# A change to a kernel

A Trainium2 kernel in Tile. Each change is traced through the code before it is run; then its result is given, and at the end why.

## The inputs

From the reference program:

~~~python
D_MODEL = 1024
BATCH = 1
SEQ = 512
DEPTH = 1
HEAD_DIM = 64
NSA_HEADS = 8
NSA_KV_GROUPS = 2
NSA_GROUP = NSA_HEADS // NSA_KV_GROUPS
NSA_WIDTH = NSA_HEADS * HEAD_DIM
NSA_KV_WIDTH = NSA_KV_GROUPS * HEAD_DIM
CMP_BLOCK = 32
CMP_STRIDE = 16
CMP_SPAN = CMP_BLOCK // CMP_STRIDE
CMP_HIDDEN = 256
SLC_BLOCK = 64
SLC_RATIO = SLC_BLOCK // CMP_STRIDE
SLC_TOPK = 16
OVERLAP_W = (1, 2, 2, 2, 1)
WINDOW = 512
WIN_QBLOCK = 128
REL_BUCKETS = 32
REL_MAX_DIST = 128
RWKV_HEADS = 8
RWKV_WIDTH = RWKV_HEADS * HEAD_DIM
LORA_W = 64
LORA_A = 64
LORA_G = 128
GN_EPS = 64e-5
D_FF = 2816
CONV_WIDTH = 3
RMS_EPS = 1e-6
NEG_INF = -1e30
FORCE = 1e9
RWKV_SIZES = (RWKV_WIDTH, RWKV_WIDTH, RWKV_WIDTH, LORA_W, LORA_A, LORA_G)
RWKV_IN_WIDTH = sum(RWKV_SIZES)
RWKV_SPLITS = tuple(np.cumsum(RWKV_SIZES)[:-1].tolist())
IN_WIDTH = sum(IN_SIZES)
IN_SPLITS = tuple(np.cumsum(IN_SIZES)[:-1].tolist())
kernel_name = 'hybrid_nsa_rwkv7_convffn'
~~~

## The kernel

This version passes the check below. Parts that the changes do not touch are left out, as marked.

~~~python
import functools
import itertools
import math
from contextlib import ExitStack
import numpy as np
import concourse.bass as bass
import concourse.tile as tile
from concourse import mybir
from concourse._compat import with_exitstack
F32 = mybir.dt.float32
F32R = mybir.dt.float32r
I32 = mybir.dt.int32
# ... lines 13 to 15 left out
PSUM = bass.MemoryType.PSUM
DRAM = bass.MemoryType.DRAM
S = 512
D = 1024
NT = S // 128
KT = D // 128
DH = 64
H = 8
NH2 = H // 2
C = 64
NCH = S // C
# ... lines 27 to 30 left out
NEG = -1e30
# ... lines 32 to 43 left out
    _n += _cnt
NROWS = _n
NR0 = ROWS["ffn_norm_g"][0]
DBG = {}
def consts_array():
    p = np.arange(128)
    q = np.arange(128)
    ident = np.eye(128)
# ... lines 52 to 58 stand in the diff
        m = np.maximum(n, 1).astype(np.float32)
        ratio = np.log(m / np.float32(16)) / np.float32(math.log(8.0))
        large = np.minimum(16 + (ratio * np.float32(16)).astype(np.int32), 31)
        return np.where(n < 16, n, large)
    dist = 255 - np.arange(384)
    oh = np.zeros((33, dist.size), np.float32)
    ok = dist >= 0
    oh[bucket(np.maximum(dist, 0)), np.arange(dist.size)] = ok
# ... lines 67 to 69 left out
def hybrid_block(ctx: ExitStack, tc: tile.TileContext, A: dict, out: bass.AP):
    nc = tc.nc
    v, sc, te = nc.vector, nc.scalar, nc.tensor
# ... lines 73 to 78 left out
    cp = ctx.enter_context(tc.tile_pool(name="const", bufs=1))
    ps = ctx.enter_context(tc.tile_pool(name="psum", bufs=1, space=PSUM))
    hp = ctx.enter_context(tc.tile_pool(name="hT", bufs=1))
    dp = ctx.enter_context(tc.tile_pool(name="dram", bufs=1, space=DRAM))
    wp = ctx.enter_context(tc.tile_pool(name="w", bufs=1))
    def pool(name, side="left"):
        cm = tc.tile_pool(name=name, bufs=1, side=side)
# ... lines 86 to 88 left out
    def bank(tag, bufs, shape=(128, 512)):
        return ps.tile(list(shape), F32, name="ps_" + tag, tag=tag, bufs=bufs)
    def mmb():
        return bank("mm", 4)
    def pa():
        return bank("a", 2)
    def pb():
        return bank("b", 2)
    def mm(o, l, r, start, stop):
        te.matmul(o, lhsT=l, rhs=r, start=start, stop=stop)
    def mm_on(o, l, r, stop):
        te.matmul(o, lhsT=l, rhs=r, start=False, stop=stop, skip_group_check=True)
    def act(o, i, f=AF.Copy, **kw):
        sc.activation(o, i, f, **kw)
    def tt(o, a, b, op):
        v.tensor_tensor(o, a, b, op=op)
    def ts(o, a, s1, s2, op0=ALU.mult, op1=ALU.add):
# ... lines 106 to 109 left out
    def stt(o, a, s, b, op0=ALU.mult, op1=ALU.add):
        v.scalar_tensor_tensor(o, a, s, b, op0=op0, op1=op1)
    kc = cp.tile([128, 416], F32, name="kc")
    ident, mask, ones, cmask = kc[:, 0:128], kc[:, 128:256], kc[:, 256:384], kc[:, 384:416]
    prm = cp.tile([128, NROWS], F32, name="prm")
    cw = cp.tile([128, 4, 2 * NF], F32, name="cw")
    xp_cm, xp = pool("x")
    xt = xp.tile([128, NT, D], F32, name="xt")
    eps1 = xp.tile([128, 1], F32, name="eps1")
    v.memset(eps1, 1e-6)
    one = xp.tile([128, 1], F32, name="one")
# ... lines 121 to 125 left out
    for t in range(NT):
        nc.sync.dma_start(xt[:, t], x_in[128 * t:128 * t + 128])
    nc.gpsimd.affine_select(ident, warm, pattern=[[-1, 128]], compare_op=ALU.is_equal, fill=0.0, base=0,
# ... lines 129 to 131 left out
    for name in ("rwkv_mu", "rwkv_w0", "rwkv_a0", "rwkv_k_k", "rwkv_k_a", "rwkv_r_k", "rwkv_ln_g", "rwkv_ln_b"):
        r0, n = ROWS[name]
        src = A[name]
        if name == "rwkv_r_k":
            src = src.rearrange("l h d -> l (h d)")
        nc.gpsimd.dma_start(pra[r0:r0 + n], src[0].rearrange("(r p) -> r p", p=128))
    ang = cp.tile([128, 8], F32, name="ang")
# ... lines 139 to 144 left out
    def rstd(ap, n, eps=1e-6, tag=""):
        p, w = ap.shape
        m, y = (cp.tile([128, 32], F32, name=k, tag=k + tag, bufs=2)[0:p, 0:w] for k in ("rs_m", "rs_y"))
        ts(m, ap, 1.0 / n, eps)
        ts(ap.bitcast(I32), m.bitcast(I32), -0.5, float(0x5f3759df))
        for i in range(3):
            tt(y, ap, ap, ALU.mult)
            stt(y, y, -0.5, m, ALU.mult, ALU.mult)
            stt(ap, y, 1.5, ap, ALU.add, ALU.mult)
    def square_sums(ss, h, xt, t, hf):
        cs = slice(512 * hf, 512 * hf + 512)
        act(h[:, cs], xt[:, t, cs], AF.Square, accum_out=ss[:, t, hf:hf + 1])
    def pair_transposes(gcols, hh, hl, hs, pair):
        cs = slice(256 * pair, 256 * pair + 256)
        pts = [pa(), pa(), pb(), pb()]
        def part(k):
            return pts[k % 4][:, 256 * (k // 4):256 * (k // 4) + 256]
        for j in range(4):
            for k in (j, j + 4):
                for i in range(2):
                    te.transpose(part(k)[:, 128 * i:128 * i + 128], hs[2 * pair + i][:, 128 * k:128 * k + 128], ident)
        for k in range(KT):
            act(hh[:, k, cs], part(k), AF.Copy, scale=gcols[:, k:k + 1])
            stt(hl[:, k, cs], part(k), gcols[:, k:k + 1], hh[:, k, cs].bitcast(F32), ALU.mult, ALU.subtract)
    def norm_tiles(pool_):
        return (cp.tile([128, NT, 2], F32, name="ss", tag="ss"),
                [pool_.tile([128, D], F32, name="h", tag="h", bufs=NT) for _ in range(NT)])
    hh = hp.tile([128, KT, S], F32R, name="hh", tag="hh")
    hl = hp.tile([128, KT, S], F32R, name="hl", tag="hl")
# ... lines 174 to 176 left out
    def weight_tiles():
        def cols(w, o, kt=KT, eng=v):
            return w[:, o:o + 128], kt, 128, eng
        def rows(w, o, n, kt=KT, eng=v):
# ... lines 181 to 191 left out
        yield from rows(w_in, O_Q, 512, eng=[v, pool_, ("spare", pool_), v])
        yield cols(w_in, O_VC)
        yield from rows(w_in, O_KS, 256, eng=[v, ("spare", v)])
        for m in range(NGA):
            yield cols(w_in, O_GA + 128 * m)
        yield from rows(w_in, O_KW, 280, eng=pool_)
# ... lines 198 to 256 left out
    def wload():
# ... lines 258 to 261 left out
        else:
            src, kt, n, eng = nxt
# ... lines 264 to 288 left out
    def wsplit_():
        if loads:
# ... lines 291 to 303 left out
            else:
                hi = wp.tile([128, kt, n], F32R, name="whi", tag="whi", bufs=2)
# ... lines 306 to 309 left out
                lo = wp.tile([128, kt, n], F32R, name="wlo", tag="wlo", bufs=2)
            ahead.append((hi, lo))
            behind.append(lambda: eng.tensor_tensor(lo, raw, hi.bitcast(F32), op=ALU.subtract))
# ... lines 313 to 318 left out
    def split_high():
        wload()
        raw, kt, n, eng = loads.pop(0)
        hi = wp.tile([128, kt, n], F32R, name="whi", tag="whi", bufs=2)
        act(hi, raw)
        def low():
            lo = wp.tile([128, kt, n], F32R, name="wlo", tag="wlo", bufs=2)
            eng.tensor_tensor(lo, raw, hi.bitcast(F32), op=ALU.subtract)
# ... lines 327 to 341 left out
    ssx = xp.tile([128, NT], F32, name="ssx")
# ... lines 343 to 346 left out
    def rstd1(r):
        m, y, z = (xp.tile([128, 1], F32, name=k, tag=k, bufs=2) for k in ("rx_m", "rx_y", "rx_z"))
        act(y, r, AF.Sqrt, scale=1.0 / D, bias=eps1)
        ts(m, r, -0.5 / D, -0.5e-6)
        v.reciprocal(y, y)
        stt(z, y, m, y, ALU.mult, ALU.mult)
        stt(r, z, 1.5, y, ALU.add, ALU.mult)
    omm = cp.tile([128, 14], F32, name="omm")
    w0h, kah, a0h, oma = (cp.tile([128, 4], F32, name=k) for k in ("w0h", "kah", "a0h", "oma"))
    with tc.manual_schedule(engines={getattr(mybir.EngineType, e) for e in ("PE", "Activation", "DVE", "Pool")}):
        pts = [mmb() if k < 4 else pa() if k < 6 else pb() for k in range(KT)]
        for i in range(NWARM):
            mm(pts[7][:, 384:512], warm, warm, True, True)
        hi = wp.tile([128, KT, 128], F32R, name="whi", tag="whi", bufs=2)
        lo = wp.tile([128, KT, 128], F32R, name="wlo", tag="wlo", bufs=2)
        raw = loads.pop(0)[0]
        def turn(t, k):
            te.transpose(pts[k][:, 128 * t:128 * t + 128], hs[t][:, 128 * k:128 * k + 128], ident)
        for t in range(NT):
# ... lines 366 to 368 left out
            cut = (0, 128, D) if t == NT - 1 else (0, D)
            for c0, c1 in zip(cut, cut[1:]):
                ts(hs[t][:, c0:c1], xt[:, t, c0:c1], r, None)
            if t < NT - 1:
                for k in range(KT - t // 2):
                    turn(t, k)
            if t == 1:
                pt = pts[7][:, 384:512]
                te.transpose(pt[:, 0:8], pr0, ident[0:8, 0:8])
                te.transpose(pt[:, 8:8 + NR0], pra, ident[0:NR0, 0:NR0])
# ... lines 379 to 383 left out
        for i in (slice(0, 4), slice(4, 8)):
            nc.gpsimd.tensor_tensor(lo[:, i], raw[:, i], hi[:, i].bitcast(F32), op=ALU.subtract)
        late.append(nc.gpsimd.tensor_copy)
        wsplit()
        for k in range(KT):
            for t in range(NT - 1 - k // 7, NT):
                turn(t, k)
            act(hh[:, k], pts[k], AF.Copy, scale=ang[:, k:k + 1])
            stt(hl[:, k], pts[k], ang[:, k:k + 1], hh[:, k].bitcast(F32), ALU.mult, ALU.subtract)
# ... lines 393 to 396 left out
        p0 = mmb()
# ... lines 398 to 406 left out
    def run(g):
        while True:
            try:
                next(g)
            except StopIteration as e:
                return e.value
    def dense_fm_g(xh, xl, kt=KT):
        hi, lo = wnext(kt, 128)
        p = mmb()
# ... lines 416 to 423 left out
    def dense_fm(xh, xl, kt=KT):
        return run(dense_fm_g(xh, xl, kt))
    gp_cm, gp = pool("tb", "right")
    ab_cm, abp = pool("ab", "right")
    rp_cm, rp = pool("rwkv", "right")
    mp_cm, mp = pool("mixl")
    tp_cm, tp = pool("rtmp")
    AR = mp.tile([128, NH2, NCH, 2, C], F32, name="AR", tag="AR")
    AB = abp.tile([128, NCH, NH2, 2, 128], F32, name="AB")
    BKT = rp.tile([128, NCH, NH2, 2, DH], F32, name="BKT")
# ... lines 434 to 441 stand in the diff
    def t2(name, bufs=1, tag=None, dt=F32):
        return tp.tile([128, S], dt, name=name, tag=tag or name, bufs=bufs)
    wa, xw = t2("wa", tag="tv"), t2("xw", tag="vx")
    ws, xsh, xsl = (tp.tile([128, 2, S], F32R, name=k) for k in ("ws", "xsh", "xsl"))
    sc.dma_start(wa[0:64], A["rwkv_w2"][0])
    sc.dma_start(wa[64:128], A["rwkv_a2"][0])
    nc.sync.dma_start(g2, A["rwkv_g2"][0])
# ... lines 449 to 451 left out
    def shift_mix(p, m, dst):
        mu = col("rwkv_mu", m)
        act(dst, p, AF.Copy, scale=omm[:, m:m + 1])
        return lambda: stt(dst[:, 1:], p[:, :-1], mu, dst[:, 1:])
    def chunks(ap):
        return ap.rearrange("p (c t) -> p c t", t=C)
    def load_late():
        for name, (r0, n) in ROWS.items():
            if r0 >= NR0:
                r0 -= NR0
                src = A[name]
                if name.startswith("cmp_pe"):
                    src = src.rearrange("l a d -> l (a d)")
                if n == 1:
                    nc.gpsimd.dma_start(prb[r0:r0 + 1, 0:64], src)
                    nc.gpsimd.dma_start(prb[r0:r0 + 1, 64:128], src)
                else:
                    nc.gpsimd.dma_start(prb[r0:r0 + n], src[0].rearrange("(r p) -> r p", p=128))
# ... lines 470 to 473 left out
    qg8 = cp.tile([128, 1], F32, name="qg8")
    def late_params():
        pt, pu = pa(), pa()
        te.transpose(pt[:, 0:NROWS - NR0], prb, ident[0:NROWS - NR0, 0:NROWS - NR0])
        te.transpose(pu[:, 0:88], cr[:, 0], ident[0:88, 0:88])
        te.transpose(pu[:, 88:176], cr[:, 1], ident[0:88, 0:88])
# ... lines 480 to 484 left out
    def products():
        hi, lo = ahead.pop(0)
        o = mmb()
# ... lines 488 to 502 left out
    def ones_column(q):
        L[q]["ep"] = tp.tile([128, NCH, C + 1], F32, name="ep", tag="ep")
        v.memset(L[q]["ep"][:, :, 0:1], 1.0)
    def head_parts(x):
        hi, lo = (t2(k, dt=F32R) for k in ("xhi", "xlo"))
        act(hi, x)
        return hi, lo, lambda: tt(lo, x, hi.bitcast(F32), ALU.subtract)
    def head_sums(hi, lo):
        o = pa()
# ... lines 512 to 514 left out
    def low_rank(p):
        cs = slice(128 * p, 128 * p + 128)
        z = pa(), pb()
        for r in range(2):
            mm(z[r], ws[:, r, cs], xsh[:, r], True, False)
            mm(z[r], ws[:, r, cs], xsl[:, r], False, True)
        return z
    def rows_of(r):
        return slice(64 * r, 64 * r + 64), slice(64 - 64 * r, 128 - 64 * r)
    def stacked_weights():
        for r in range(2):
            i, o = rows_of(r)
            act(ws[i, r], wa[i])
            tt(ws[o, r], wa[i], ws[i, r].bitcast(F32), ALU.subtract)
    def stacked_tokens():
        for r in range(2):
# ... lines 531 to 533 left out
            for q in (i, o):
                tt(xsl[q, r], xw[i], xsh[i, r].bitcast(F32), ALU.subtract)
    def values_tok(p):
        pt = pb()
        for i in range(4):
            te.transpose(pt[:, 128 * i:128 * i + 128], L[p]["vx"][:, 128 * i:128 * i + 128], ident)
# ... lines 540 to 545 left out
    def gram(p):
        bh = L[p]["bh"]
        pt = [pb(), pa()]
        for c in range(NCH):
            for r in range(2):
                rs = slice(64 * r, 64 * r + 64)
                te.transpose(pt[r][:, 64 * c:64 * c + 64], bh[rs, c, r:r + 2].rearrange("p a t -> p (a t)"),
                             ident[rs, rs])
        banks = [[mmb(), mmb()], [mmb() if p < NH2 - 1 else pb(), pa()]]
        for c0, b in zip(range(0, NCH, 4), banks):
            for i in range(4):
                for r in range(2):
                    rs = slice(64 * r, 64 * r + 64)
                    mm(b[r][:, 128 * i:128 * i + 128], bh[rs, c0 + i, r:r + 2].rearrange("p a t -> p (a t)"),
                       AR[rs, p, c0 + i].rearrange("p a t -> p (a t)"), True, True)
        def turned():
            for r in range(2):
                act(BKT[:, :, p, r, :], pt[r].rearrange("p (c j) -> p c j", c=NCH))
        def masked():
            for c0, b in zip(range(0, NCH, 4), banks):
                for r in range(2):
                    tt(AB[:, c0:c0 + 4, p, r, :], b[r].rearrange("p (c t) -> p c t", c=4),
                       mask[:, None, :].to_broadcast([128, 4, 128]), ALU.mult)
                    yield
        return turned, masked()
    with tc.manual_schedule(engines={getattr(mybir.EngineType, e) for e in ("PE", "Activation", "DVE", "Pool")}):
# ... lines 572 to 587 left out
        mixed = shift_mix(o, 13, sg)
        mixed()
        act(sg, sg, AF.Tanh, scale=0.5)
        ts(sg, sg, 0.25, 0.25)
        for q in range(NH2 + 1):
# ... lines 593 to 623 left out
            act(cl, z[0], AF.Tanh, scale=0.5, bias=w0h[:, q:q + 1])
            aa = t2("aa")
            act(aa, z[1], AF.Tanh, scale=0.5, bias=a0h[:, q:q + 1])
# ... lines 627 to 630 left out
            act(kk, kx, AF.Square, scale=col("rwkv_k_k", q))
            v.tensor_tensor_scan(out=cl, data0=scanm.rearrange("p c t -> p (c t)"), data1=cl, initial=0.0,
                                 op0=ALU.mult, op1=ALU.add)
# ... lines 634 to 636 left out
            act(ep[:, :, 1:], chunks(cl), AF.Exp)
# ... lines 638 to 644 left out
            act(rn, rn, AF.Exp, scale=-0.5)
# ... lines 646 to 656 left out
            stt(kk, kx, col("rwkv_k_k", q), rn, ALU.mult, ALU.mult)
            mixed()
            pi = t2("pi")
            act(pi, cl, AF.Exp, scale=-1.0)
# ... lines 661 to 663 left out
            stt(AR[:, q, :, 1, :], chunks(rx), 1.0, ep[:, :, 1:], ALU.mult, ALU.mult)
            stt(AR[:, q, :, 0, :], chunks(kk), -1.0, ep[:, :, 0:C], ALU.mult, ALU.mult)
            next(masked, None)
            stt(kk, aa, 1.0, kk, ALU.add, ALU.mult)
            if q < NH2 - 1:
                ones_column(q + 1)
            bh = L[q]["bh"] = tp.tile([128, NCH, 3, C], F32, name="bh", tag="bh")
            stt(bh[:, :, 0, :], chunks(kk), 0.5, chunks(pi), ALU.mult, ALU.mult)
# ... lines 672 to 677 left out
            stt(kx, kx, 1.0, aa, ALU.mult, ALU.mult)
            stt(bh[:, :, 1, :], chunks(kx), 1.0, chunks(pi), ALU.mult, ALU.mult)
            tv = t2("tv")
            stt(tv, rx, col("rwkv_r_k", q), kx, ALU.mult, ALU.mult)
# ... lines 682 to 699 left out
    m2_cm, m2 = pool("mix2")
    sg_cm, sgp = pool("sig")
    spare = sgp.tile([128, 2, 1024], F32R, name="spare", tag="sg0")
    sg1 = sgp.tile([128, 4, S], F32, name="sg1", tag="sg1")
# ... lines 704 to 714 left out
    for k in range(31):
# ... lines 716 to 718 left out
        stt(tmv, Nn[:, k + 1:, k:k + 1].to_broadcast([128, m, n]), 1.0,
            Tn[:, k:k + 1, 0:n].to_broadcast([128, m, n]), ALU.mult, ALU.mult)
        stt(Tn[:, k + 1:, 0:n], tmv, 1.0, Tn[:, k + 1:, 0:n], ALU.mult, ALU.add)
    def dense_tok_g(n, xh, xl, kt=KT, halves=False, ends=False):
        banks = [mmb() for _ in range(NT)]
        step = 1024 // n
        tiles = [list(range(k0, min(k0 + step, kt))) for k0 in range(0, kt, step)]
        def split_end(parts):
            qs = slice(128 * NT - 128, 128 * NT)
            banks.append(pb())
            for c0, o in ((0, banks[NT - 1][:, 0:256]), (256, banks[NT][:, 0:256])):
                cs = slice(c0, c0 + 256)
                for part in range(2):
                    for ks, w in parts:
                        for i, k in enumerate(ks):
                            mm(o, xh[:, k, qs], w[part][:, i, cs], c0 > 0 and part == 0 and k == parts[0][0][0],
                               part == 1 and k == kt - 1)
                            if part == 0:
                                mm(o, xl[:, k, qs], w[0][:, i, cs], False, False)
        def passes(parts, ts_):
            for part in range(2):
                for ks, w in parts:
                    for i, k in enumerate(ks):
                        for t in ts_:
                            qs = slice(128 * t, 128 * t + 128)
                            if part == 0:
                                mm(banks[t][:, 0:n], xh[:, k, qs], w[0][:, i], k == 0, False)
                                mm(banks[t][:, 0:n], xl[:, k, qs], w[0][:, i], False, False)
                            else:
                                mm(banks[t][:, 0:n], xh[:, k, qs], w[1][:, i], False, k == kt - 1)
                    if len(ts_) > 1:
                        yield
        for j, ks in enumerate(tiles[:-2]):
            parts = [(ks, wnext(len(ks), n))]
            for ts_ in ([range(2), range(2, NT)] if halves and j == 0 else [range(NT)]):
                yield from passes(parts, ts_)
        last = [(ks, wnext(len(ks), n)) for ks in tiles[-2:]]
        for t in range(NT):
            if ends and t == NT - 1:
# ... lines 758 to 760 left out
            if t < NT - 1:
                yield
        return banks
    def dense_tok(*a, **kw):
        return run(dense_tok_g(*a, **kw))
    QK = m2.tile([128, 4096], F32, name="QK", tag="QK")
    qn = QK[:, 0:2048].rearrange("p (t c) -> p t c", t=NT)
    kn = QK[:, 2048:3072].rearrange("p (t b c) -> p t b c", t=NT, b=2)
    Dc = QK[:, 3072:4096].rearrange("p (a g t) -> p a g t", a=2, g=2)
    vt = m2.tile([128, NT, 2, 128], F32, name="vt")
# ... lines 771 to 777 stand in the diff
        for g in range(2):
            for r in range(2):
                act(Dc[64 * r:64 * r + 64, a, g, :], p[64 * g:64 * g + 64, r::2])
    windows(0, kcp)
    urgent.append(1)
    bq = dense_tok(512, hh, hl, halves=True)
    for t in range(NT):
        act(qn[:, t], bq[t])
        for h in range(H):
# ... lines 787 to 790 left out
    nc.gpsimd.memset(rbx[32:33], NEG)
    sc.dma_start(rbx[0:32], A["rel_bias"])
    sc.dma_start(oh, A["onehot"])
    pt = pa()
# ... lines 795 to 797 left out
    for i in range(2):
        vb = QK[64 * i:64 * i + 8, 2560:2752]
        act(vb, pt[64 * i:64 * i + 8, 0:192])
        sc.dma_start(vd.rearrange("h (i m) -> h i m", m=385)[:, :, 192 * i:192 * i + 192],
                     vb[:, None, :].to_broadcast([8, 16, 192]))
    def kv_proj(b, n):
        bkv = yield from dense_tok_g(n, hh, hl)
        for t in range(NT):
# ... lines 806 to 809 left out
            if b == 1:
                act(gts[:, t], bkv[t][:, 256:280], AF.Tanh, scale=0.5)
        if b == 1:
            norm_keys(1)
    def norm_keys(b):
        rstd(kss[:, b].rearrange("p t h -> p (t h)"), DH)
        for t in range(NT):
            nc.gpsimd.tensor_tensor(heads(kn[:, t, b]), heads(kn[:, t, b]),
                                    kss[:, b, t, :, None].to_broadcast([128, 2, DH]), op=ALU.mult)
    run(kv_proj(0, 256))
    sg0 = sgp.tile([128, 4, S], F32, name="sg0", tag="sg0")
# ... lines 821 to 829 left out
    def half(g, b):
        return slice(64 * g + 32 * b, 64 * g + 32 * b + 32)
    def below(q0):
        ptr = [pa(), pb()]
# ... lines 834 to 842 left out
    def left(q0):
        ptr = [pa(), pb()]
# ... lines 845 to 855 left out
    with tc.manual_schedule(engines={mybir.EngineType.PE, mybir.EngineType.Pool, mybir.EngineType.SP}):
        for m in range(NGA):
            act(siga[m], dense_fm(hh, hl), AF.Tanh, scale=0.5)
# ... lines 859 to 867 left out
        for t in range(NT):
            nc.gpsimd.tensor_tensor(heads(qn[:, t]), heads(qn[:, t]), qss[:, t, :, None].to_broadcast([128, 8, DH]),
# ... lines 870 to 874 left out
    kg = col("k_norm_g")
    vcb = kc[:, 128:384].rearrange("p (b d) -> p b d", d=DH)
    def compress():
        Rk = [[w.rearrange("p (j g n) -> p j g n", j=8, g=2) for w in ws]
              for ws in ((sg0[:, 1], sg0[:, 3]), (sg0[:, 2], sg1[:, 0]))]
        for a, s_ in enumerate("kv"):
# ... lines 881 to 883 left out
            for g in range(2):
                dv = Dc[:, a, g].rearrange("p (n j) -> p j n", j=8)
                for jh in range(2):
                    tt(Rk[a][jh][:, :, g, 0:31], dv[:, :, jh:31 + jh],
                       prm[:, r0 + 8 * jh:r0 + 8 * jh + 8, None].to_broadcast([128, 8, 31]), ALU.add)
# ... lines 889 to 892 left out
        kcs = cp.tile([32, 2], F32, name="kcs")
        yield
        hx = mmb()[:, 0:256]
# ... lines 896 to 908 left out
        act(hid, hid, AF.Tanh, scale=math.sqrt(2.0 / math.pi))
        stt(hid, hid, 1.0, hx, ALU.add, ALU.mult)
        yield
        pt = mmb()
        for m in range(2):
            te.transpose(pt[:, 128 * m:128 * m + 128], hid[:, 128 * m:128 * m + 128], ident)
        act(hidT.rearrange("p m a n -> p (m a n)"), pt[:, 0:256])
        yield
        kc_ps = mmb()
# ... lines 918 to 920 left out
        nc.gpsimd.memset(vcb, 0.0)
        for g in range(2):
            for e in range(2):
                bs = slice(64 * g + 32 * e, 64 * g + 32 * e + 32)
                for m in range(2):
                    mm(kc_ps[bs, 128:192], hidT[:, m, 1, 32 * g:32 * g + 32], cw2[:, 1, m], m == 0, m == 1)
        for g in range(2):
            for e in range(2):
                bs = slice(64 * g + 32 * e, 64 * g + 32 * e + 32)
                act(vcb[bs, 2 * g + e], kc_ps[bs, 128:192], AF.Copy, scale=0.5)
        for g in range(2):
            act(kcd[:, g, 0], kc_ps[0:32, 64 * g:64 * g + 64], AF.Copy, scale=0.5)
            act(kcd[:, g, 1], kcd[:, g, 0], AF.Square, accum_out=kcs[:, g:g + 1])
        rstd(kcs, DH)
        for g in range(2):
            ts(kcd[:, g, 1], kcd[:, g, 0], kcs[:, g:g + 1], None)
            ts(kcd[:, g, 0], kcd[:, g, 0], kcs[:, g:g + 1], None)
        yield
        pt = mmb()
# ... lines 940 to 947 stand in the diff
        v.tensor_reduce(n1, Ys, axis=AX.X, op=ALU.add)
        ts(n1, n1, -1.0 / DH, None)
        tt(Ys, Ys, bc, ALU.add)
        sq = tp.tile([128, H, DH], F32, name="sq", tag="o", bufs=2)
        act(sq, Ys, AF.Square)
        v.tensor_reduce(n1, sq, axis=AX.X, op=ALU.add)
        rstd(n1, DH, 64e-5, "g")
        tt(Ys, Ys, bc, ALU.mult)
        yield
        qs = slice(C * c0, C * c0 + 128)
        pt = pa()
        gg = pb()
        o = tp.tile([128, NH2, 128], F32, name="o", tag="o", bufs=2)
        for p in range(NH2):
            ps_ = slice(128 * p, 128 * p + 128)
            te.transpose(pt[:, ps_], Ys[:, 2 * p:2 * p + 2].rearrange("p h d -> p (h d)"), ident)
            mm(gg[:, ps_], g2[:, ps_], sg[:, qs], True, True)
        for p in range(NH2):
            act(o[:, p], pt[:, 128 * p:128 * p + 128], AF.Identity, scale=col("rwkv_ln_g", p),
                bias=col("rwkv_ln_b", p))
        tt(o, o, BO[:, :, qs], ALU.add)
        tt(BO[:, :, qs], o, gg.rearrange("p (a t) -> p a t", a=NH2), ALU.mult)
    def fill_chain():
# ... lines 971 to 976 left out
        ts(gts, gts, 0.25, 0.25)
        yield
        for m in range(NGA, KT):
            next(cp_, None)
            act(siga[m], (yield from dense_fm_g(hh, hl)), AF.Tanh, scale=0.5)
            yield
        assert next(cp_, 0) == 0
        for m in range(NGB):
            act(tb[m], (yield from dense_fm_g(hh, hl)), AF.Tanh, scale=0.5)
            yield
# ... lines 987 to 1003 stand in the diff
    def x_own(c, X, ps_=range(NH2)):
        for p in ps_:
            for r in range(2):
                o = hsl(1 - r)
                mm(X[hsl(r), 64 * p:64 * p + 64], AB[o, c, p, r, 0:64], UV[o, c, p, r, :], p == 0,
                   c == 0 and p == NH2 - 1)
    with tc.manual_schedule(engines={mybir.EngineType.PE, mybir.EngineType.SP}):
# ... lines 1011 to 1014 left out
        for c in range(NCH):
            Y = pa()
# ... lines 1017 to 1023 left out
            Xs = tp.tile([128, NH2, DH], F32, name="Xs", tag="Xs", bufs=2)
# ... lines 1025 to 1027 left out
            if c < NCH - 1:
                X = pb()
            for p in range(NH2):
                for r in range(2):
                    mm(U[hsl(r), 64 * p:64 * p + 64], AB[hsl(r), c, p, r, 0:64], Xs[hsl(r), p], True, True)
                if c < NCH - 1:
# ... lines 1034 to 1037 left out
            if c < NCH - 1:
                Mp = pa()
# ... lines 1040 to 1042 left out
                M1 = tp.tile([128, NH2, DH], F32, name="M", tag="M", bufs=2)
                mpv = Mp[:, 0:256].rearrange("p (a d) -> p a d", d=DH)
                pc = PC[:, :, c:c + 1].to_broadcast([128, NH2, DH])
                if M0 is None:
                    tt(M1, mpv, pc, ALU.mult)
                else:
                    tt(M1, M0, mpv, ALU.add)
                    tt(M1, M1, pc, ALU.mult)
# ... lines 1051 to 1054 left out
            if c % 2 == 0:
                Ys = tp.tile([128, H, DH], F32, name="Ys", tag="Ys", bufs=2)
            for r in range(2):
                act(Ys[hsl(c % 2), r::2, :], Y[hsl(1 - r), 0:256].rearrange("p (h d) -> p h d", d=DH))
            if c % 2 == 1:
                gn = group_norm(c - 1, Ys)
                if c < NCH - 1:
                    next(gn)
            M0 = M1
# ... lines 1064 to 1071 stand in the diff
            next(fill, None)
            if gn is not None and c % 2 == 0:
                run(gn)
                gn = None
    close(rp_cm)
    qk_cm, qk = pool("qk", "right")
    qst = qk.tile([128, H, S], F32R, name="qst")
    KH = qk.tile([128, 2, 2, S], F32R, name="KH")
    KL = qk.tile([128, 2, 2, S], F32R, name="KL")
    def queries(p):
        pt = pa()
        for t in range(NT):
            te.transpose(pt[:, 128 * t:128 * t + 128], qn[:, t, 128 * p:128 * p + 128], ident)
        for r in range(2):
            i, o = slice(64 * r, 64 * r + 64), slice(64 - 64 * r, 128 - 64 * r)
            act(qst[i, 2 * p + r], pt[i], AF.Copy, scale=qg8[i])
            stt(qst[o, 2 * p + r], pt[i], qg8[i], qst[i, 2 * p + r].bitcast(F32), ALU.mult, ALU.subtract)
    def keys(b):
        pt = pb()
        for t in range(NT):
            te.transpose(pt[:, 128 * t:128 * t + 128], kn[:, t, b], ident)
        for g in range(2):
            i = slice(64 * g, 64 * g + 64)
            act(KH[i, b, g], pt[i], AF.Copy, scale=kg[i])
            stt(KL[i, b, g], pt[i], kg[i], KH[i, b, g].bitcast(F32), ALU.mult, ALU.subtract)
        for g in range(2):
            i, o = slice(64 * g, 64 * g + 64), slice(64 - 64 * g, 128 - 64 * g)
# ... lines 1099 to 1103 left out
    def ob_parts(t, behind=None):
        qs = slice(128 * t, 128 * t + 128)
        act(obT[:, 0, :, qs], BO[:, :, qs])
        low = v.tensor_tensor(obT[:, 1, :, qs], BO[:, :, qs], obT[:, 0, :, qs].bitcast(F32), op=ALU.subtract)
# ... lines 1108 to 1110 left out
    with tc.manual_schedule(engines=KTS):
        obT = mp.tile([128, 2, NH2, S], F32R, name="obT", tag="AR")
# ... lines 1113 to 1115 left out
        for t in range(NT - 1):
            ob_parts(t)
        next(fill, None)
        queries(1)
        keys(1)
        next(fill, None)
        queries(2)
        next(fill, None)
# ... lines 1124 to 1143 stand in the diff
        hi, lo = wnext(kt, 128)
        p = db[nd[0] % 2]
        nd[0] += 1
        for k in range(kt):
            mm(p, hi[:, k], xh[:, k], k == 0, False)
            yield
            mm(p, hi[:, k], xl[:, k], False, False)
            yield
# ... lines 1152 to 1156 left out
    def fillers():
        for m in range(KT):
            if m + NGB < KT:
                act(tb[m + NGB], (yield from dense_steps(hh, hl, KT)), AF.Tanh, scale=0.5)
                yield
            stt(tb[m], tb[m], 1.0, (yield from dense_steps(obT[:, 0], obT[:, 1], NH2)), ALU.add, ALU.mult)
# ... lines 1163 to 1167 left out
    oaT = m2.tile([128, 2, NH2, S], F32R, name="oaT", tag="QK")
    ev = [0]
    Ps, PTk, maxima = {}, {}, []
    PTs = hp.tile([128, 8, S], F32, name="PTs", tag="hh")
    Pb = [at.tile([128, 4 * S], F32, name="P0"), gp.tile([128, 4 * S], F32, name="P1", tag="BO")]
    P23 = hp.tile([128, 2, 4 * S], F32, name="P23", tag="hl")
    Pb += [P23[:, 0], P23[:, 1]]
    def evac(pt):
        PT = PTs[:, ev[0] % 8]
        if ev[0] % 2 == 0 or ev[0] in (3, 15, 27):
            act(PT, pt)
        else:
            v.tensor_copy(PT, pt)
# ... lines 1181 to 1218 stand in the diff
        N = 128 * (qt + 1)
        R = 4 * len(bs)
        P = Pb[units.index(u) % 4][:, 0:R * N].rearrange("p (r n) -> p r n", n=N)
        nm = at.tile([128, 8], F32, name="nm", tag="nm", bufs=2)
        sm = at.tile([128, 8], F32, name="sm", tag="sm", bufs=2)
        per = 4 // (qt + 1)
        nb = R // per
        both = len(bs)
        for i0 in range(0, R, per):
            sp = pa()
            rows = []
            for x in range(0, per, both):
                j = (i0 + x) // both
                h, o = 4 * g + j, sp[:, N * x:N * (x + both)]
                mm(o, qst[:, h, qs], KH[:, bs[0]:bs[-1] + 1, g, 0:N], True, False)
                mm(o, qst[:, h, qs], KL[:, bs[0]:bs[-1] + 1, g, 0:N], False, True)
                rows += [(4 * y + j, h, o[:, N * y:N * y + N]) for y in range(both)]
            for i, h, o in rows:
                maxima.append(v.tensor_tensor_reduce(
                    out=P[:, i], in0=o, in1=BT[:, h, 384 - 128 * qt:512],
                    scale=-1.0, scalar=-NEG, op0=ALU.add, op1=ALU.min, accum_out=nm[:, i:i + 1]))
                act(P[:, i], P[:, i], AF.Exp, scale=-1.0, bias=nm[:, i:i + 1], accum_out=sm[:, i:i + 1])
# ... lines 1241 to 1246 left out
    def scale(u):
        qt, g, bs = u
# ... lines 1249 to 1251 left out
        for x, b in enumerate(bs):
            tt(sm[:, 4 * x:4 * x + 4], sm[:, 4 * x:4 * x + 4], gts[:, qt, 12 * g + 1 + b:12 * g + 12:3], ALU.mult)
        for i in range(R):
            if i % 2 if u in quarters else i % 4 == 3:
                act(P[:, i], P[:, i], AF.Copy, scale=sm[:, i:i + 1])
# ... lines 1257 to 1263 left out
    def quarter_values(u):
        qt, g, bs = u
        N = 128 * (qt + 1)
        Ps.pop(u)
        if not Oq:
            Oq.extend([Ob, tb3, pb(), pb()])
        T = quarters[u].rearrange("p (b a r n) -> p b r a n", b=2, a=2, n=N)
        def out(i, r):
            return Oq[i][64 * r:64 * r + 64, 64 * g:64 * g + 64].rearrange("p (a n) -> p a n", a=2)
        for b in bs:
            for j in range(N // 32):
                for r in range(2):
                    for i in range(4):
# ... lines 1277 to 1287 stand in the diff
                ov = Oq[i][:, 0:128].rearrange("p (a n) -> p a n", n=32)
                act(oaT[:, 0, :, qs], ov)
                tt(oaT[:, 1, :, qs], ov, oaT[:, 0, :, qs].bitcast(F32), ALU.subtract)
    def turns(u):
        qt, g, bs = u
        P, _ = Ps.pop(u)
        PTk[u] = []
        for x in range(len(bs)):
            for k in range(qt + 1):
                j = len(PTk[u])
                pt = pb() if j < 2 else tb3 if j == 2 else Ob if u == units[0] else db[nd[0] % 2]
                for i in range(4):
                    te.transpose(pt[:, 128 * i:128 * i + 128], P[:, 4 * x + i, 128 * k:128 * k + 128], ident)
                PTk[u].append((bs[x], k, evac(pt)))
    def values(u):
        qt, g, bs = u
        qs = slice(128 * qt, 128 * qt + 128)
        O = Ob[:, 256 * g:256 * g + 256]
        PT = PTk.pop(u)
        for b, k, T in PT:
            for r in range(2):
# ... lines 1309 to 1318 stand in the diff
            act(oaT[:, 0, 2 * g:2 * g + 2, qs], ov)
            tt(oaT[:, 1, 2 * g:2 * g + 2, qs], ov, oaT[:, 0, 2 * g:2 * g + 2, qs].bitcast(F32), ALU.subtract)
    units = [(qt, g, (b,)) for qt in (3, 2) for g in range(2) for b in range(2)]
    units += [(qt, g, (0, 1)) for qt in (1, 0) for g in range(2)]
    PTq = PTs.rearrange("p a s -> p (a s)")
    quarters.update({units[10]: PTq[:, 2048:3072], units[11]: PTq[:, 3072:4096]})
# ... lines 1325 to 1331 stand in the diff
        for i, u in enumerate(units):
            if u not in quarters:
                turns(u)
            if i in (4, 8, 9):
                compressed_t({4: 2, 8: 1, 9: 0}[i])
            if i < 4:
                replicas(i)
            if i < 8:
                mid = [lambda: None, functools.partial(scale, units[i + 1])]
                if i == 0:
                    mid.insert(1, functools.partial(compressed_t, 3))
                scores(units[i + 2], nfill[i], mid)
            elif i == 8:
                scores(units[10], nfill[i], [lambda: None, functools.partial(scale, units[9])])
                scale(units[10])
            elif i == 9:
                scores(units[11], nfill[i], [functools.partial(quarter_turns, units[10], (0, 1))])
                scale(units[11])
# ... lines 1350 to 1356 stand in the diff
                values(u)
            quarter_turns(units[11], (0, 1) if i == 9 else ())
        filler(100)
    hold.clear()
    lows()
    dbg("oaT", oaT.bitcast(F32))
    close(at_cm)
# ... lines 1364 to 1367 left out
    mTl = me.tile([128, KT, S], F32R, name="mTl")
    mTh = mp.tile([128, KT, S], F32R, name="mTh", tag="AR")
    for m in range(KT):
        cs = slice(128 * m, 128 * m + 128)
        pA = dense_fm(oaT[:, 0], oaT[:, 1], 4)
        ta = me.tile([128, S], F32, name="ta", tag="ta", bufs=2)
        stt(ta, siga[m], 1.0, pA, ALU.add, ALU.mult)
        tt(ta, ta, tb[m], ALU.add)
        act(mTh[:, m], ta)
        tt(mTl[:, m], ta, mTh[:, m].bitcast(F32), ALU.subtract)
# ... lines 1378 to 1380 left out
    hh = h2p.tile([128, KT, S], F32R, name="hh2")
    hl = h2p.tile([128, KT, S], F32R, name="hl2")
# ... lines 1383 to 1385 left out
    x1 = xr.tile([128, NT, D], F32, name="x1")
# ... lines 1387 to 1391 left out
    x1d = dp.tile([2, 128, NT, 512], F32, name="x1d")
    ssr = ntp.tile([128, NT], F32, name="ssr")
    gn2 = cols("ffn_norm_g")
    def add(t, hf, bank_):
        cs = slice(512 * hf, 512 * hf + 512)
        tt(x1[:, t, cs], x1[:, t, cs], bank_, ALU.add)
# ... lines 1398 to 1401 left out
    def norm2(pair):
        t = 2 * pair
        r = ssr[:, t:t + 2]
        tt(r, ss[:, t:t + 2, 0], ss[:, t:t + 2, 1], ALU.add)
        rstd(r, D)
        act(hs[t], x1[:, t], AF.Copy, scale=r[:, 0:1])
        ts(hs[t + 1], x1[:, t + 1], r[:, 1:2], None)
    bo = dense_tok(512, mTh, mTl)
    for t in range(NT):
        add(t, 0, bo[t])
    for i in range(KT // 2):
        raw = loads.pop(0)[0]
        act(Wh[:, 2 * i:2 * i + 2], raw)
        tt(Wl[:, 2 * i:2 * i + 2], raw, Wh[:, 2 * i:2 * i + 2].bitcast(F32), ALU.subtract)
# ... lines 1416 to 1419 left out
    with tc.manual_schedule(engines=KTS):
        for t in range(NT):
            qs = slice(128 * t, 128 * t + 128)
            p = mmb()
            for w in (Wh, Wl):
                for k in range(KT):
                    mm(p, mTh[:, k, qs], w[:, k], w is Wh and k == 0, w is Wl and k == KT - 1)
                    if w is Wh:
                        mm(p, mTl[:, k, qs], w[:, k], False, False)
            add(t, 1, p)
# ... lines 1430 to 1434 left out
        lead = [mmb(), mmb()]
        tiles = [ahead.pop(0) for _ in range(2)]
        for pair in range(2):
            cs = slice(256 * pair, 256 * pair + 256)
            if pair:
                pair_transposes(gn2, hh, hl, hs, 1)
            for k in range(KT):
                for (hi, _), p in zip(tiles, lead):
                    mm(p[:, cs], hi[:, k], hh[:, k, cs], pair == 0 and k == 0, False)
                    mm(p[:, cs], hi[:, k], hl[:, k, cs], False, False)
            for (_, lo), p in zip(tiles, lead):
                for k in range(KT):
                    mm(p[:, cs], lo[:, k], hh[:, k, cs], False, pair == 1 and k == KT - 1)
# ... lines 1448 to 1461 left out
    def conv(p, f, c):
        act(c, p, AF.Identity, scale=cw[:, 2, f:f + 1], bias=cw[:, 3, f:f + 1])
        stt(c[:, 1:], p[:, :-1], cw[:, 1, f:f + 1], c[:, 1:])
        stt(c[:, 2:], p[:, :-2], cw[:, 0, f:f + 1], c[:, 2:])
# ... lines 1466 to 1471 left out
    def token_sums():
        for kh in range(2):
            def total(o, K, i):
                ks, ns = slice(4 * K + 2 * kh, 4 * K + 2 * kh + 2), slice(256 * i, 256 * i + 256)
                tt(o, hh[:, ks, ns].bitcast(F32), hl[:, ks, ns].bitcast(F32), ALU.add)
# ... lines 1477 to 1479 left out
            tt(y, y, x, ALU.subtract)
            yield
            total(z, 0, 0)
            tt(x, z, x, ALU.subtract)
            stt(z, y, -1.0, z, ALU.mult, ALU.subtract)
            yield
            total(w, 1, 0)
            stt(w, w, -1.0, z, ALU.mult, ALU.subtract)
            for j, o in enumerate((y, z, x, w)):
                hi, lo = sum_parts(j, kh)
                act(hi, o)
                tt(lo, o, hi.bitcast(F32), ALU.subtract)
                if j % 2:
                    yield
    def moving(j, k):
        if j < 0:
            K, i = {-1: (0, 0), -2: (1, 0), -3: (1, 1)}[j]
            ns = slice(256 * i, 256 * i + 256)
# ... lines 1498 to 1500 left out
    def halves(hi, lo, x):
        act(hi, x)
        tt(lo, x, hi.bitcast(F32), ALU.subtract)
    def two_quarters():
        return [wp.tile([128, 2, 4, 128], F32R, name=k, tag=k, bufs=2) for k in ("whi", "wlo")]
# ... lines 1506 to 1527 left out
        more = loads[0][3] == "quarters"
# ... lines 1529 to 1572 left out
    for js, last, froms in (((1, 5, 6), (1, 6, 5), ((1, 0, 0), (5, 0, 1), (6, 1, 1))),
                            ((7, 3), (7, 3), ((7, 0, 1), (3, 1, 1))), ((2, 4), (2, 4), ((2, 1, 0),))):
        for c, n in CH:
            items += [(j, c, n) for j in (last if c + n == NFH else js)]
            at = {q[0]: k for k, q in enumerate(items) if q[1] == c}
# ... lines 1578 to 1670 left out
        two = quartered() if n_ in QUARTERED else lead if n_ == 0 else None
# ... lines 1672 to 1705 left out
    def add_out(t, hf, x, cs=slice(0, 512), queue=None):
# ... lines 1707 to 1710 left out
    def product(k):
# ... lines 1712 to 1716 left out
        for i in range(2):
            qs = slice(128 * i, 128 * i + 128)
# ... lines 1719 to 1807 left out
~~~

## The check

Each version is built for the chip and then run in the instruction-level simulator with its race detector on. The run must end, and the outputs must be finite and agree with the reference within bounds. A version can fail by a data race, a semaphore race, a deadlock, NaN or inf, wrong values, a read of memory that it has not written, or a refusal by the build. The simulator fills memory that was never written with NaN and refuses most reads of bytes that still belong to an earlier tile. Tile gives a tile its slot at its first write; tiles of one tag take their slots in the order in which the code first writes them, while other ready work may be reordered; a deadlock over slots is found when the kernel is built.

## Change 1, to the kernel above

~~~diff
--- before.py
+++ after.py
@@ -52,7 +52,7 @@
     s, t = p[:, None] % C, q[None, :] % C
     mask = np.where(q[None, :] < C, s < t, s <= t)
     ones = (p[:, None] // DH) == (q[None, :] // DH)
-    cmask = p[:, None] >= np.arange(32)[None, :] * 16 + 31
+    cmask = p[:, None] % 32 >= np.arange(32)[None, :] * 16 + 31
     return np.concatenate([ident, mask, ones, cmask], axis=1).astype(np.float32)
 def onehot_array():
     def bucket(n):
@@ -434,8 +434,8 @@
     UV = rp.tile([128, NCH, NH2, 2, DH], F32, name="UV")
     BO = gp.tile([128, 4, S], F32, name="BO", tag="BO")
     PC = rp.tile([128, NH2, NCH], F32, name="PC")
-    sg = gp.tile([128, S], F32, name="sg", tag="sg")
-    g2 = gp.tile([128, 512], F32, name="g2", tag="g2")
+    sg2 = gp.tile([128, 1024], F32, name="sg2", tag="sg")
+    sg, g2 = sg2[:, 0:512], sg2[:, 512:1024]
     scanm = tp.tile([128, NCH, C], F32, name="scanm")
     v.memset(scanm, 1.0)
     v.memset(scanm[:, :, 0:1], 0.0)
@@ -771,7 +771,7 @@
     gts = m2.tile([128, NT, 24], F32, name="gts")
     qss = m2.tile([128, NT, 8], F32, name="qss")
     kss = m2.tile([128, 2, NT, 2], F32, name="kss")
-    KC = m2.tile([128, 2, 2, 32], F32R, name="KC")
+    KC = m2.tile([128, 2, 32], F32, name="KC")
     def heads(ap):
         return ap.rearrange("p (h d) -> p h d", d=DH)
     def windows(a, p):
@@ -940,8 +940,7 @@
         for g in range(2):
             te.transpose(pt[:, 32 * g:32 * g + 32], kcd[:, g].rearrange("p a d -> p (a d)"), ident[0:32, 0:32])
         ptv = pt[:, 0:64].rearrange("p (g n) -> p g n", g=2)
-        act(KC[:, :, 0], ptv, AF.Copy, scale=kg)
-        stt(KC[:, :, 1], ptv, kg, KC[:, :, 0].bitcast(F32), ALU.mult, ALU.subtract)
+        act(KC, ptv, AF.Copy, scale=kg)
     def group_norm(c0, Ys):
         n1 = tp.tile([128, H], F32, name="n1", tag="n1", bufs=2)
         bc = n1[:, :, None].to_broadcast([128, H, DH])
@@ -987,17 +986,36 @@
     ABf = AB.rearrange("p c a r t -> p (c a r t)")
     BT = ABf[:, 0:H * S].rearrange("p (h n) -> p h n", h=H)
     tb = [ABf[:, S * (H + m):S * (H + m) + S] for m in range(KT)]
-    BC = cp.tile([128, 2, 2, 2, 56], F32, name="BC")
+    BB = cp.tile([128, 2, 62], F32, name="BB")
+    GG = cp.tile([128, 4, NT, 2], F32, name="GG")
+    CT = cp.tile([128, 2, 128], F32, name="CT")
+    nc.gpsimd.memset(BB[:, :, 37:62], NEG)
     def bias_rows(a):
         o = 127 - 16 * a
         nc.sync.dma_start(BT[16 * a:16 * a + 16, :, 256:512],
                           vd[:, 0:16 * 384].rearrange("h (i m) -> i h m", m=384)[:, :, o:o + 256])
-    def bias_compressed():
-        nc.gpsimd.memset(BC.rearrange("p j g e n -> p (j g e) n")[:, :, 31:56], NEG)
+    def compressed_tables():
+        pt = mmb()
+        bt = BT.rearrange("p (g j e) n -> p g e j n", g=2, j=2)
+        gt = gts.rearrange("p q (g j e x) -> p g e x q j", g=2, j=2, e=2)
+        for r in range(4):
+            rows = slice(32 * r, 32 * r + 32)
+            for i in range(4):
+                at_ = slice(32 * i, 32 * i + 32)
+                mm(pt[rows, 8 * i:8 * i + 8].rearrange("p (q j) -> p q j", j=2), ident[at_, at_],
+                   gt[at_, r // 2, r % 2, 0], True, True)
+            mm(pt[rows, 32:66].rearrange("p (j n) -> p j n", j=2), ident[0:32, 0:32],
+               bt[0:32, r // 2, r % 2, :, 255:512:16], True, True)
+        act(GG.rearrange("p i q j -> p (i q j)"), pt[:, 0:32])
+        bb = pt[:, 32:66].rearrange("p (j n) -> p j n", j=2)
+        act(BB[:, :, 20:37], bb)
+        act(BB[:, :, 0:20], bb[:, :, 0:1].to_broadcast([128, 2, 20]))
+    def compressed_scores():
+        Z = [mmb(), mmb()]
         for j in range(2):
-            src = BT.rearrange("p (g j e) n -> p j g e n", g=2, j=2)[:, j]
-            v.tensor_copy(BC[:, j, :, :, 0:15], src[:, :, :, 256:257].to_broadcast([128, 2, 2, 15]))
-            v.tensor_copy(BC[:, j, :, :, 15:31], src[:, :, :, 271:512:16])
+            for r in range(4):
+                mm(Z[j][32 * r:32 * r + 32], KC[:, r // 2], qst[:, 4 * (r // 2) + 2 * j + r % 2].bitcast(F32), True, True)
+            v.transpose(SC[:, j], Z[j])
     fill = fill_chain()
     def hsl(r, n=64):
         return slice(64 * r, 64 * r + n)
@@ -1064,8 +1082,6 @@
             if 4 <= c < 6:
                 for a in range(4 * c - 16, 4 * c - 12):
                     bias_rows(a)
-            if c == NCH - 2:
-                bias_compressed()
             if c == NCH - 1:
                 for h0 in range(0, H, 4):
                     act(BT[:, h0:h0 + 4, 0:256], BT[:, h0:h0 + 4, 256:257].to_broadcast([128, 4, 256]))
@@ -1124,20 +1140,19 @@
         queries(3)
         next(fill, None)
         next(fill, None)
+        compressed_tables()
         run(gn)
+        SC = gp.tile([128, 2, 512], F32, name="SC", tag="sg")
+        compressed_scores()
         for _ in fill:
             pass
     close(tp_cm)
-    sC2 = gp.tile([128, 512], F32, name="sC2", tag="sg").rearrange("p (a h n) -> p a h n", a=2, n=32)
     at_cm, at = pool("att")
     Vr = at.tile([128, 4, 2, 128], F32, name="Vr")
-    sq = gp.tile([128, 384], F32, name="sq", tag="g2")
-    sCq, vcr = sq[:, 0:256], sq[:, 256:384].rearrange("p (g d) -> p g d", g=2)
+    CTs = [SC[:, :, 384:512], CT, CT, CT]
     def replicas(i):
         for q in range(4):
             nc.gpsimd.dma_start(Vr[32 * i:32 * i + 32, q], vt[32 * q:32 * q + 32, 0])
-        for g in range(2):
-            nc.gpsimd.dma_start(vcr[32 * i:32 * i + 32, g], vcb[64 * g:64 * g + 32, 2 * g])
     Ob, db, tb3 = mmb(), [mmb(), mmb()], mmb()
     nd = [0]
     def dense_steps(xh, xl, kt):
@@ -1181,38 +1196,26 @@
         ev[0] += 1
         return PT
     def compressed(qt):
-        qs = slice(128 * qt, 128 * qt + 128)
-        pc = (Ob if qt == NT - 1 else pa()).rearrange("p (j g e a n) -> p j g e a n", j=2, g=2, e=2, a=2)
-        for h in range(H):
-            g, j, e = h // 4, h // 2 % 2, h % 2
-            mm(pc[:, j, g, e], qst[:, h, qs], KC[:, g], True, True)
-        sC = sC2[:, qt % 2]
-        mx = at.tile([128, H], F32, name="mx", tag="mx", bufs=2)
-        pcs = pc.rearrange("p j g e a n -> p (j g e) a n")
-        tt(sC, pcs[:, :, 0], BC.rearrange("p j g e n -> p (j g e) n")[:, :, 24 - 8 * qt:56 - 8 * qt], ALU.add)
-        tt(sC, sC, pcs[:, :, 1], ALU.add)
-        if qt == NT - 1:
-            yield
+        cs = slice(128 * qt, 128 * qt + 128)
+        sC = SC[:, :, cs].rearrange("p j (i n) -> p j i n", n=32)
+        mx = at.tile([128, 2, 4], F32, name="mx", tag="mx", bufs=2)
+        bc = mx[:, :, :, None].to_broadcast([128, 2, 4, 32])
+        for i in range(4):
+            o = 30 - 8 * qt - 2 * i
+            tt(sC[:, :, i], sC[:, :, i], BB[:, :, o:o + 32], ALU.add)
         v.tensor_reduce(mx, sC, axis=AX.X, op=ALU.max)
-        tt(sC, sC, mx[:, :, None].to_broadcast([128, H, 32]), ALU.subtract)
-        act(sC, sC, AF.Exp)
+        tt(sC, sC, bc, ALU.subtract)
+        act(SC[:, :, cs], SC[:, :, cs], AF.Exp)
         if qt == 0:
-            tt(sC, sC, cmask[:, None, :].to_broadcast([128, H, 32]), ALU.mult)
+            tt(sC[:, :, 0], sC[:, :, 0], cmask[:, None, :].to_broadcast([128, 2, 32]), ALU.mult)
         v.tensor_reduce(mx, sC, axis=AX.X, op=ALU.add)
         ts(mx, mx, 1e-30, None, op0=ALU.max)
         v.reciprocal(mx, mx)
-        mxv = mx.rearrange("p (j g e) -> p j g e", j=2, g=2)
-        tt(mxv, mxv, gts[:, qt].rearrange("p (g j e x) -> p j g e x", g=2, j=2, e=2)[:, :, :, :, 0], ALU.mult)
-        tt(sC, sC, mx[:, :, None].to_broadcast([128, H, 32]), ALU.mult)
+        tt(mx, mx, GG[:, :, qt].rearrange("p i j -> p j i"), ALU.mult)
+        tt(sC, sC, bc, ALU.mult)
     def compressed_t(qt):
-        sC = sC2[:, qt % 2]
-        if qt == 0:
-            v.transpose(sCq, sC.rearrange("p h n -> p (h n)"))
-            return
-        pt = tb3 if qt == NT - 1 else db[nd[0] % 2] if qt == 2 else pa()
         for j in range(2):
-            te.transpose(pt[:, 128 * j:128 * j + 128], sC[:, 4 * j:4 * j + 4].rearrange("p h n -> p (h n)"), ident)
-        act(sC.rearrange("p h n -> p (h n)"), pt[:, 0:256])
+            v.transpose(CTs[qt][:, j], SC[:, j, 128 * qt:128 * qt + 128])
     def scores(u, n, mid=()):
         qt, g, bs = u
         qs = slice(128 * qt, 128 * qt + 128)
@@ -1277,11 +1280,10 @@
                         qi = slice(32 * i, 32 * i + 32)
                         mm(out(i, r), Vr[qi, j, b, 64 * g:64 * g + 64], T[qi, b, r, :, 32 * j:32 * j + 32],
                            b + j == 0, False)
-        sv = sCq.rearrange("p (j g e n) -> p g e j n", j=2, g=2, e=2)
-        for r in range(2):
-            for i in range(4):
-                qi = slice(32 * i, 32 * i + 32)
-                mm(out(i, r), vcr[qi, g], sv[qi, g, r], False, True)
+        for i in range(4):
+            for r in range(2):
+                ke = slice(64 * g + 32 * r, 64 * g + 32 * r + 32)
+                mm(out(i, r), vcb[ke, 2 * g + r], CTs[0][ke, :, 32 * i:32 * i + 32], False, True)
         if g == 1:
             for i in range(4):
                 qs = slice(32 * i, 32 * i + 32)
@@ -1309,10 +1311,10 @@
                 mm(O[64 * r:64 * r + 64].rearrange("p (a q) -> p a q", a=2), vt[:, k, b, 64 * g:64 * g + 64],
                    T.rearrange("p (h q) -> p h q", h=4)[:, r::2, :], b == 0 and k == 0, b == 1 and k == qt and len(bs) == 1)
         if bs[0] == 0:
-            sCT = sC2[:, qt % 2].rearrange("p h n -> p (h n)")
+            sCT = CTs[qt]
             for j in range(2):
                 for e in range(2):
-                    mm(O[64 * e:64 * e + 64, 128 * j:128 * j + 128], vcb[:, 2 * g + e], sCT[:, 128 * j:128 * j + 128],
+                    mm(O[64 * e:64 * e + 64, 128 * j:128 * j + 128], vcb[:, 2 * g + e], sCT[:, j],
                        False, j == 1 and len(bs) == 2)
         if bs[-1] == 1:
             ov = O.rearrange("p (a q) -> p a q", a=2)
@@ -1325,7 +1327,7 @@
     nfill = [5, 5, 6, 6, 7, 8, 10, 10, 10, 9, 9, 6]
     hold.append(None)
     with tc.manual_schedule(engines=KTS):
-        run(compressed(3))
+        compressed(3)
         scores(units[0], 12, [lambda: None, functools.partial(ob_parts, NT - 1, maxima)])
         scale(units[0])
         scores(units[1], 12)
@@ -1350,7 +1352,7 @@
             else:
                 filler(nfill[i])
             if i in (1, 5, 7):
-                run(compressed({1: 2, 5: 1, 7: 0}[i]))
+                compressed({1: 2, 5: 1, 7: 0}[i])
             if u in quarters:
                 quarter_values(u)
             else:
~~~

### Trace

1. The hunks, in order.
- `cmask` uses `p % 32`.
- `sg` and `g2` become halves of `sg2` [128,1024], tag `sg`; tag `g2` goes.
- `KC` becomes F32 [128,2,32], written by one `act`; its low part goes.
- `BC` gives way to `BB`, `GG`, `CT` in `cp`. `compressed_tables` writes one `mm` bank; `compressed_scores` writes two and transposes them into `SC`.
- The `bias_compressed` call goes.
- `SC` [128,2,512] takes tag `sg`; `sC2`, `sq`, `vcr` and the `vcr` DMAs go; `CTs` is new.
- `compressed` works in place on `SC`; `compressed_t` becomes two `v.transpose`.
- `quarter_values` reads `vcb[ke]` and `CTs[0]`; `values` reads `CTs[qt]`.
- `run(compressed(..))` becomes a plain call, and the function no longer yields.

2. Space and slots. Tag `sg` is 4096 bytes, equal to the two old 2048-byte tags. `cp` loses 1792 bytes and gains 496 + 128 + 1024 = 1648. Does `SC` wait for ever on `sg2`? The printed readers, `mm(gg[:, ps_], g2[:, ps_], sg[:, qs], ...)`, sit in `group_norm`, and `run(gn)` precedes `compressed_scores()`, so the slot is freed in time. Tag `mm` has four slots; `pt` is drained by three `act`s, and `Z` takes two.

3. Scores. `kcd[:, g, 0]` and `kcd[:, g, 1]` both hold the normalised keys, so `KC` carries the same keys on partitions 0-63 and 64-127. `qst` stacks high and low parts on the two halves, so the product is key times (high + low). `Z[j][32r:32r+32]` holds head 4(r//2) + 2j + r%2, K = 128, N = 512, one bank. `queries(3)` comes earlier; the call of `queries(0)` is among the lines left out. The vector transpose works in 32×32 blocks, so `SC[:, j]` has partition (r, token % 32) and column (token // 32, key). Shapes agree.

4. Bias indices. From `bias_rows`, with rows of 385 read at stride 384, `BT[p, h, n]` has distance 384 + p − n. `BB[20 + m]` takes column 255 + 16m: distance 129 + p' − 16m, 17 columns for `255:512:16`, 34 with j, matching `32:66`. Key c reads index o + c, so m = 10 − 8qt − 2i + c and the distance is 128qt + 32i + p' − 16c − 31, as required. For qt = 3, i = 3, o = 0; for qt = 0, i = 0, o = 30 and the slice ends at 62. Columns 0:20, 20:37 and 37:62 all have writers. Column 255 is written by `act(BT[:, h0:h0 + 4, 0:256], ...)` at c = 7, before the call. The table is right.

5. Mask and gates. Only tokens 0-30 lack a valid key, which is qt = 0, i = 0; `p % 32 >= 16c + 31` holds for p' = 31, c = 0 alone. `pt[rows r, 8i + 2q + j]` takes the gate of token 128q + 32i + p', which matches `GG` as (i q j). Both close.

6. The matmuls of `compressed_tables`. For r = 0: i = 0 has operands at partitions 0-31, output `pt[0:32, 0:8]`; i = 1 operands at 32-63, output `pt[0:32, 8:16]`; i = 2 at 64-95, `16:24`; i = 3 at 96-127, `24:32`; then the bias matmul from partitions 0-31 into `pt[0:32, 32:66]`. For r = 3 the same four row tiles write `pt[96:128]`. The written-bits do no harm: each matmul has start set and nothing accumulates. Can the writes overlap in time? The Trainium skill, "TensorE: Matmul & The Clock Gate", states that matmuls on distinct row groups run concurrently, starting a few nanoseconds apart. The Trainium skill, "PSUM — Partial Sum Buffer", states that different row tiles may not touch one bank at once, that software must separate them, and that such writes of one tiling mode into one bank and quadrant raise the collision error at four or more fp32 columns. Here each gate matmul writes eight columns, and the bias matmul 34. All go into the single tile `pt = mmb()`, back to back on the tensor engine, and Tile gives two TensorE instructions queue order only. No semaphore, manual dependency or other-engine access stands between them in the printed function. Four row tiles write one bank × quadrant unordered: a PSUM bank conflict.

7. `quarter_values`. `vcb[ke, 2g + r]` is the block written by `act(vcb[bs, 2 * g + e], ...)`, and `CTs[0][ke]` starts at the same partition, so the operands are legal. The old code kept row tile i on bank `Oq[i]`. Now row tile 2g + r accumulates into `Oq[i][64r:64r+64]`, which row tile i wrote just before. For g = 0 the loop above ends with r = 1, i = 0..3, from row tiles 0..3; the new matmul (i = 0, r = 1) comes from row tile 1 into `Oq[0][64:128]`, last written by row tile 0 five matmuls earlier. This is a second case of the same conflict, much later in the program.

8. Lifetime of `CT`, shared by qt = 2, 1, 0. `units[4]` = (2,0,(0,)), `units[6]` = (2,1,(0,)), `units[8]` = (1,0,(0,1)), `units[9]` = (1,1,(0,1)). Trip 4 writes qt = 2; `values` reads it on trips 4 and 6. Trip 8 writes qt = 1 and `values(units[8])` reads it. Trip 9 runs `compressed_t(0)` near the top and `values(u)` at the bottom, where `sCT = CTs[1]` is the same `CT`. Earlier qt = 0 went to its own `sCq`. Tile orders write and read as written, so group 1 of tokens 128-255 receives the probabilities of tokens 0-127: finite and wrong.

9. The rest. `compressed_t(3)` transposes `SC[:, j, 384:512]` onto itself; source and destination coincide block for block, and the Trainium skill does not say how an in-place transpose behaves. `compressed(2)`, `(1)`, `(0)` run on trips 1, 5, 7, ahead of their transposes on 4, 8, 9. In `values`, `vcb[:, 2g + e]` is zero outside its 32 partitions through `nc.gpsimd.memset(vcb, 0.0)`, so it picks one head. The vector inputs of `compressed` all start at partition 0. The removed DMAs fed only the removed `vcr` matmul.

10. Weighing. The printed lines give no ground for a refusal or a slot deadlock. The conflict of step 6 is present on every schedule and is met before attention begins; step 7 repeats it later. The overwrite of step 8 is also certain, but it appears only when outputs are compared, and would decide the result only if the conflict went unreported. The forecast is a failure by a PSUM bank conflict in `compressed_tables`, with wrong values as the runner-up.

Verdict before the run: it fails with a data race (chance of passing: 3 in 100).

### Result

The version failed with a data race.

~~~text
PsumBankConflict: PSUM bank conflict (core 0): PE WRITE(ps_mm_3398) and the earlier PE WRITE(ps_mm_3398) both use PSUM bank 3, partitions 0-31, and nothing orders them: the earlier instruction is PE instruction #1835 and engine PE is only synchronized with PE instructions through #1782. PSUM collision: two Tensor Engine matmuls from different row tiles (stationary operands at SBUF partitions 0 and 32, tiling mode 32x32) write the same PSUM bank quadrant (partitions 0-31 and 0-31) without ordering. The PE array runs different row tiles of one tiling mode concurrently; on trn2 this is NRT error 1004 (PSUM_COLLISION) at 4 or more fp32 columns per matmul and silently wrong sums at 1-2 columns.
Prior Instruction I-3399 :  PE Matmult out=[dt.float32@ps_mm_3398_set:[[512, 32], [1, 8]]] in=[dt.float32@gts_1386_set:[[96, 32], [24, 4], [6, 2]], dt.float32@kc_69_set:[[416, 32], [1, 32]]] start_tensor_calc=True stop_tensor_calc=True tile_size=(32, 32) tile_position=(0, 0) 
Current Instruction I-3400 :  PE Matmult out=[dt.float32@ps_mm_3398_set+8:[[512, 32], [1, 8]]] in=[dt.float32@gts_1386_set+3072:[[96, 32], [24, 4], [6, 2]], dt.float32@kc_69_set+13344:[[416, 32], [1, 32]]] start_tensor_calc=True stop_tensor_calc=True tile_size=(32, 32) tile_position=(32, 0) 
~~~

## Trying a fix

Step 6 found this fault: I-3399 and I-3400 are its i = 0 and i = 1 gate matmuls, row tiles 0 and 32, both into `ps_mm_3398`, bank 3, partitions 0-31. Full-K operands with identity columns remove the row tiles; steps 7 and 8 name two further slips to mend.

~~~diff
--- before.py
+++ after.py
@@ -1003,8 +1003,8 @@
             for i in range(4):
                 at_ = slice(32 * i, 32 * i + 32)
-                mm(pt[rows, 8 * i:8 * i + 8].rearrange("p (q j) -> p q j", j=2), ident[at_, at_],
-                   gt[at_, r // 2, r % 2, 0], True, True)
-            mm(pt[rows, 32:66].rearrange("p (j n) -> p j n", j=2), ident[0:32, 0:32],
-               bt[0:32, r // 2, r % 2, :, 255:512:16], True, True)
+                mm(pt[rows, 8 * i:8 * i + 8].rearrange("p (q j) -> p q j", j=2), ident[:, at_],
+                   gt[:, r // 2, r % 2, 0], True, True)
+            mm(pt[rows, 32:66].rearrange("p (j n) -> p j n", j=2), ident[:, 0:32],
+               bt[:, r // 2, r % 2, :, 255:512:16], True, True)
         act(GG.rearrange("p i q j -> p (i q j)"), pt[:, 0:32])
         bb = pt[:, 32:66].rearrange("p (j n) -> p j n", j=2)
@@ -1150,5 +1150,5 @@
     at_cm, at = pool("att")
     Vr = at.tile([128, 4, 2, 128], F32, name="Vr")
-    CTs = [SC[:, :, 384:512], CT, CT, CT]
+    CTs = [SC[:, :, 384:512], CT, CT, SC[:, :, 384:512]]
     def replicas(i):
         for q in range(4):
@@ -1283,6 +1283,5 @@
         for i in range(4):
             for r in range(2):
-                ke = slice(64 * g + 32 * r, 64 * g + 32 * r + 32)
-                mm(out(i, r), vcb[ke, 2 * g + r], CTs[0][ke, :, 32 * i:32 * i + 32], False, True)
+                mm(out(i, r), vcb[:, 2 * g + r], CTs[0][:, :, 32 * i:32 * i + 32], False, True)
         if g == 1:
             for i in range(4):
~~~

All table matmuls now span 128 rows, and identity columns select the same 32 partitions. In `quarter_values` the zeros of `vcb` select the head, so no second 32-row tile enters a bank. `CTs` already gave qt = 0 the slice `SC[:, :, 384:512]`; the list must give qt = 3 that slice too, since `compressed_t(3)` and its values finish before qt = 0 is written. Risks are the mix of tiling modes in `Oq`, the in-place transpose and left-out lines. Chance of passing: 77 in 100.

The patched version stopped with an error in the simulator.

~~~text
RuntimeError: this transposing instruction writes a block's results over that block's input or a later one's, which is refused. Write the output to bytes that the input does not cover.
~~~

### A second try, on top of the first

The run no longer reports the first fault's bank conflict, but the first patch brought in a fault of its own. The message refuses a transposing instruction whose output covers its input. `CTs` is indexed by qt, so the first try's last entry sent `compressed_t(3)` from `SC[:, j, 384:512]` onto the same bytes. Before that edit entry 0 was the `SC` slice and entries 1 to 3 were `CT`, so steps 8 and 9 misread the list, and the first try was wrong to mend step 8. The order is sound: qt = 3 goes to `CT` on trip 0 and is read on trips 0 and 2; qt = 2 replaces it on trip 4, qt = 1 on trip 8. On trip 9 qt = 0 goes to the `SC` slice, by then dead. The repair restores that entry and keeps the two full-height matmul edits.

~~~diff
--- before.py
+++ after.py
@@ -1150,5 +1150,5 @@
     at_cm, at = pool("att")
     Vr = at.tile([128, 4, 2, 128], F32, name="Vr")
-    CTs = [SC[:, :, 384:512], CT, CT, SC[:, :, 384:512]]
+    CTs = [SC[:, :, 384:512], CT, CT, CT]
     def replicas(i):
         for q in range(4):
~~~

Every transpose now reads and writes different bytes: qt = 3, 2 and 1 go from their `SC` columns to `CT`, and qt = 0 goes from columns 0-127 to columns 384-511. Each is written only after the last read of what it replaces. The zero blocks of `vcb` still confine the full-height products. What remains is a fault later in attention that the stop hid, such as the mix of tiling modes in `Oq`, or one resting on left-out lines. Chance of passing: 85 in 100.

The patched version passed the check.

The run confirms that the patch cures the reported conflict and that `CTs` was right as the change wrote it. The `quarter_values` edit passed, but no run tested it alone, and the patched version was not run on a chip. The edited matmuls take full 128-partition operands in place of 32-row tiles. Try 1's "the list must give qt = 3 that slice too" is false: qt = 3 belongs in `CT`.

## Why change 1 failed

The deciding rule comes from the Trainium skill, "PSUM — Partial Sum Buffer": different row tiles may not write one bank quadrant at the same time, and software must separate them. With 8 columns per matmul, a chip would raise error 1004.

Before the change, the 32-row matmuls in `quarter_values` were protected by one bank `Oq[i]` per row tile, and `compressed_tables` did not exist.

The second message adds a rule for this case: this transposing instruction, with input and output both in `SC`, may not write over input that its own or a later block reads.

The trace in hindsight. Step 6 decided it. Step 7's conflict was not reached by the first run, and the patched version removes it.

Step 8 is false in "Trip 9 runs `compressed_t(0)` near the top and `values(u)` at the bottom, where `sCT = CTs[1]` is the same `CT`": `compressed_t(0)` writes `CTs[0]`, which is `SC[:, :, 384:512]`, so it leaves `CT` alone. Its opening "shared by qt = 2, 1, 0" is false as well, since entries 1 to 3 share `CT`, and so is its end: group 1 of tokens 128-255 receives its own probabilities. "Also certain" in step 10 is therefore false too. Step 9's "onto itself" is false of the change: there qt = 3 goes into `CT`, so its in-place doubt is void. Only try 1's edit made that transpose in place, and it was refused. Step 3 left `queries(0)` to left-out lines.

To carry over. When a change adds matmuls whose operands are 32-partition slices such as `ident[at_, at_]`, list for each PSUM bank and quadrant which operand start partitions write it. Where two different row tiles of one tiling mode write into one and nothing orders them, give them separate PSUM tiles, use full 128-partition operands, or make the second wait for the first to complete. Before mending a list such as `CTs`, write out which index each entry serves.
